# A change to a kernel

A Trainium2 kernel in Tile for eight cores. Each change is traced through the code before it is run; then its result is given, and at the end why.

## The inputs

From the reference program:

~~~python
D_MODEL = 1024
BATCH = 1
SEQ = 1024
DEPTH = 1
N_HEADS = 8
HEAD_DIM = 64
ATTN_WIDTH = N_HEADS * HEAD_DIM
IDX_HEADS = 8
IDX_DIM = 64
TOPK_MAX = 256
Q_BLOCK = 64
POOL_WIDTH = D_MODEL - ATTN_WIDTH
POOL_WINDOWS = (2, 4, 8, 16)
N_POOL_GROUPS = len(POOL_WINDOWS)
POOL_GROUP_DIM = POOL_WIDTH // N_POOL_GROUPS
D_FF = -(-8 * D_MODEL // (3 * 256)) * 256
ROPE_THETA = 10000.0
LN_EPS = 1e-5
ALPHA = (2.0 * DEPTH) ** 0.25
BETA = (8.0 * DEPTH) ** -0.25
N_MOD = 6
IN_SPLITS = (ATTN_WIDTH, ATTN_WIDTH, ATTN_WIDTH, POOL_WIDTH,
             IDX_HEADS * IDX_DIM, IDX_DIM, IDX_HEADS)
W_IN_COLS = sum(IN_SPLITS)
kernel_name = "hymba_dsa_pool_deepnorm_adaln"
_drawn_inputs = setup_float32
def setup_float32(seed: int = 0) -> dict:
    key = jax.random.key(0)
    ks = jax.random.split(key, 16)
    f32 = jnp.float32
    x = jax.random.normal(ks[0], (BATCH, SEQ, D_MODEL), f32)
    c = jax.random.normal(ks[1], (BATCH, D_MODEL), f32)
    w_mod = jax.random.normal(ks[2], (DEPTH, D_MODEL, N_MOD * D_MODEL), f32) * (0.5 * D_MODEL ** -0.5)
    b_mod = 0.02 * jax.random.normal(ks[3], (DEPTH, N_MOD * D_MODEL), f32)
    col_scale = np.concatenate([
        np.full(ATTN_WIDTH, 1.0), np.full(ATTN_WIDTH, 1.0),
        np.full(ATTN_WIDTH, BETA), np.full(POOL_WIDTH, BETA),
        np.full(IDX_HEADS * IDX_DIM, 1.0), np.full(IDX_DIM, 1.0), np.full(IDX_HEADS, 1.0)
    ]).astype(np.float32) * (D_MODEL ** -0.5)
    w_in = jax.random.normal(ks[4], (DEPTH, D_MODEL, W_IN_COLS), f32) * jnp.asarray(col_scale)
    w_pool = jax.random.normal(ks[5], (DEPTH, N_POOL_GROUPS, POOL_GROUP_DIM, POOL_GROUP_DIM), f32) * (POOL_GROUP_DIM ** -0.5)
    pool_scale = 1.0 + 0.1 * jax.random.normal(ks[6], (DEPTH, POOL_WIDTH), f32)
    w_o = jax.random.normal(ks[7], (DEPTH, D_MODEL, D_MODEL), f32) * (BETA * D_MODEL ** -0.5)
    ln1_g = 1.0 + 0.02 * jax.random.normal(ks[8], (DEPTH, D_MODEL), f32)
    ln1_b = 0.02 * jax.random.normal(ks[9], (DEPTH, D_MODEL), f32)
    w_gate = jax.random.normal(ks[10], (DEPTH, D_MODEL, D_FF), f32) * (D_MODEL ** -0.5)
    w_up = jax.random.normal(ks[11], (DEPTH, D_MODEL, D_FF), f32) * (BETA * D_MODEL ** -0.5)
    w_down = jax.random.normal(ks[12], (DEPTH, D_FF, D_MODEL), f32) * (BETA * D_FF ** -0.5)
    ln2_g = 1.0 + 0.02 * jax.random.normal(ks[13], (DEPTH, D_MODEL), f32)
    ln2_b = 0.02 * jax.random.normal(ks[14], (DEPTH, D_MODEL), f32)
    return {"x": x, "c": c, "w_mod": w_mod, "b_mod": b_mod, "w_in": w_in,
            "w_pool": w_pool, "pool_scale": pool_scale, "w_o": w_o,
            "ln1_g": ln1_g, "ln1_b": ln1_b, "w_gate": w_gate, "w_up": w_up,
            "w_down": w_down, "ln2_g": ln2_g, "ln2_b": ln2_b}
def setup_float32(seed=0):
    import zlib
    import numpy as np
    out = dict(_drawn_inputs(seed))
    spreads = {}
    factors = {'b_mod': 8.0,
     'pool_scale': 8.0,
     'ln1_g': 8.841,
     'ln1_b': 8.357,
     'ln2_g': 7.54,
     'ln2_b': 7.87}
    for name, (base, spread) in spreads.items():
        noise = np.random.default_rng([zlib.crc32(name.encode()), seed]).standard_normal(out[name].shape)
        drawn = base * np.exp(spread * noise) if base else spread * noise
        out[name] = __import__('jax').numpy.asarray(drawn.astype(out[name].dtype))
    for name, factor in factors.items():
        out[name] = (out[name] * factor).astype(out[name].dtype)
    return out
def setup_inputs():
    return {k: jnp.asarray(v).astype(jnp.bfloat16) for k, v in setup_float32(0).items()}
~~~

## The kernel

This version passes the check below.

~~~python
import numpy as np
import ml_dtypes
import concourse.bass as bass
from concourse import mybir
from concourse.libnrt import PhysicalAddress, get_dma_mask_from_physical, logical_to_physical_core_id
from concourse.kernels.custom_comms.operand import DstId, remote_transfer
from statistics import NormalDist
from contextlib import ExitStack, contextmanager
BF = mybir.dt.bfloat16
F32 = mybir.dt.float32
I16 = mybir.dt.int16
I32 = mybir.dt.int32
A = mybir.AluOpType
AF = mybir.ActivationFunctionType
AX = mybir.AxisListType
ET = mybir.EngineType
RG = [list(range(8))]
ALPHA = 2.0 ** 0.25
EPS = 1e-5
WINS = (2, 4, 8, 16)
BW = 8192
NIT = 8
def input_shard_spec():
    return {}
def _tables():
    bf = ml_dtypes.bfloat16
    pool = np.zeros((8, 128, 2, 512), np.float32)
    cap = np.zeros((8, 128, 1024), np.float32)
    csT = np.zeros((8, 128, 2, 128), np.float32)
    row = np.zeros((8, 128, 5), np.float32)
    nd = NormalDist()
    inv = 10000.0 ** (-np.arange(0, 64, 2) / 64.0)
    for r in range(8):
        tok = np.array([128 * j + 16 * r + i for j in range(8) for i in range(16)])
        prev = tok - 16
        for g, w in enumerate(WINS):
            for a in range(128):
                t = tok[a]
                cnt = min(t + 1, w)
                d = t - tok
                pool[r, :, 0, g * 128 + a] = ((d >= 0) & (d < w)) / cnt - (d == 0)
                d = t - prev
                pool[r, :, 1, g * 128 + a] = ((d >= 0) & (d < w) & (prev >= 0) & (d <= 16) & (tok // 128 == t // 128)) / cnt
        pool[r, :, 0, :] *= np.tile((tok[:, None] // 128 == tok[None, :] // 128), (1, 4))
        cap[r] = np.where(np.arange(1024)[None, :] <= tok[:, None], 32768.0, -32768.0)
        ang = tok[None, :] * inv[np.arange(128) % 32][:, None]
        csT[r, :, 0, :] = np.cos(ang)
        csT[r, :, 1, :] = np.sin(ang)
        for a, t in enumerate(tok):
            n = t + 1
            row[r, a, 0] = nd.inv_cdf(1 - min(256, 0.995 * n) / n) if n > 256 else 0.0
            row[r, a, 1] = 1.0 if n > 256 else 0.0
            row[r, a, 2] = 0.0 if n > 256 else -32768.0
            row[r, a, 4] = 1.0 / (8000.0 if 256 < n < 266 else 16000.0 if 256 < n < 292 else 32000.0)
            row[r, a, 3] = 0.0 if n > 256 else 2048.0
    rot = np.zeros((128, 128), np.float32)
    for m in range(128):
        b, d = m // 64 * 64, m % 64
        if d < 32:
            rot[b + d + 32, m] = -1.0
        else:
            rot[b + d - 32, m] = 1.0
    ident = np.zeros((128, 2, 128), np.float32)
    ident[:, 0] = np.eye(128)
    ident[:, 1] = rot
    i24 = np.tile(np.arange(1, 25, dtype=np.float32)[None, None], (8, 128, 1))
    return (pool.astype(bf), cap.astype(bf), csT.astype(bf), ident.astype(bf),
            np.concatenate([row, i24], 2).astype(np.float32))
def kernel(tc, ins, outs):
    nc = tc.nc
    t_pool, t_cap, t_cs, t_id, t_row = _tables()
    T_pool = nc.inline_tensor(t_pool, name="t_pool")
    T_cap = nc.inline_tensor(t_cap, name="t_cap")
    T_cs = nc.inline_tensor(t_cs, name="t_cs")
    T_id = nc.inline_tensor(t_id, name="t_id")
    T_row = nc.inline_tensor(t_row, name="t_row")
    x_d = ins["x"][0]
    wmod_d = ins["w_mod"][0].rearrange("(k p) n -> p k n", p=128)
    win_d = ins["w_in"][0].rearrange("(k p) n -> p k n", p=128)
    ld = nc.sync.dma_start
    la = nc.scalar.dma_start
    mm = nc.tensor.matmul
    V, S, G = nc.vector, nc.scalar, nc.gpsimd
    st = ExitStack()
    with st:
        P = st.enter_context(tc.sbuf_pool(name="P", bufs=1))
        ps = st.enter_context(tc.psum_pool(name="ps", bufs=1))
        st.enter_context(tc.manual_schedule(engines={ET.PE, ET.Activation, ET.DVE, ET.Pool, ET.SP}))
        def bank(shape=(128, 512), dt=F32):
            return ps.tile(list(shape), dt, name="mm", tag="mm", bufs=5)
        def w8(name, shape):
            return P.tile(list(shape), BF, name=name, tag="W8", bufs=9)
        def t_(name, shape, dt=BF, **kw):
            return P.tile(list(shape), dt, name=name, **kw)
        cT = t_("cT", [128, 8])
        la(out=cT[:], in_=ins["c"][0].rearrange("(k p) -> p k", p=128))
        ident = t_("ident", [128, 2, 128])
        w_ia = t_("w_ia", [128, 8, 584], tag="wia", bufs=1)
        for k in range(2):
            la(out=w_ia[:, k, :], in_=win_d[:, k, 2048:2632])
        la(out=ident[:], in_=T_id[:, :, :])
        pid = nc.sync.partition_id()
        def wm_tile(n):
            return P.tile([128, 8, 256], BF, name=n, tag="wm", bufs=2)
        brow = t_("brow", [1, 3, 256])
        hb = pid % 2
        goff = pid * 256 + 2048 + (pid // 4) * 2048
        def ld_mod(t, i, off):
            for k in range(0, 8, 2):
                ld(out=t[:, k:k + 2, :], in_=wmod_d[:, k:k + 2, bass.ds(off, 256)])
            ld(out=brow[:, i, :], in_=ins["b_mod"][0:1, bass.ds(off, 256)])
        def ld_win(t, c0, n=512):
            for k in range(8):
                ld(out=t[:, k, :], in_=win_d[:, k, c0:c0 + n])
        wmA = wm_tile("wmA")
        ld_mod(wmA, 0, pid * 256)
        x_own = t_("x_own", [128, 1024])
        xj = x_d.rearrange("(j q) d -> j q d", q=128)
        for k in range(2):
            ld(out=x_own[:, 512 * k:512 * k + 512], in_=xj[:, bass.ds(pid * 16, 16), 512 * k:512 * k + 512])
        cs = t_("cs", [128, 2, 128])
        for k in range(2, 8):
            ld(out=w_ia[:, k, :], in_=win_d[:, k, 2048:2632])
        ld(out=cs[:], in_=T_cs[bass.ds(pid, 1), :, :, :].rearrange("o p a b -> (o p) a b"))
        w_k, w_v, w_q, w_u = [w8(n, (128, 8, 512)) for n in ("w_k", "w_v", "w_q", "w_u")]
        ld_win(w_k, 512)
        rowt = t_("rowt", [128, 29], F32)
        ld(out=rowt[:], in_=T_row[bass.ds(pid, 1), :, :].rearrange("o p a -> (o p) a"))
        cap = t_("cap", [128, 1024], tag="e6", bufs=1)
        wmG = wm_tile("wmG")
        ld_mod(wmG, 1, goff)
        for k in range(2):
            ld(out=cap[:, 512 * k:512 * k + 512], in_=T_cap[bass.ds(pid, 1), :, 512 * k:512 * k + 512].rearrange("o p a -> (o p) a"))
        ld_win(w_q, 0)
        wo = t_("wo", [128, 8, 1024])
        wo_d = ins["w_o"][0].rearrange("(k p) n -> p k n", p=128)
        def ld_wo(ks, by_half):
            for a, b in [(a, b) for a in (range(2) if by_half else ks) for b in (ks if by_half else range(2))]:
                for k, s in (((b, a) if by_half else (a, b)),):
                    ld(out=wo[:, k, 512 * s:512 * s + 512], in_=wo_d[:, k, 512 * s:512 * s + 512])
        x_prev = t_("x_prev", [128, 1024], tag="e2", bufs=1)
        xo = x_d[112:1008, :].rearrange("(j q) d -> j q d", q=128)
        ptab = t_("ptab", [128, 2, 512], tag="e3", bufs=1)
        for k in range(2):
            c = slice(512 * k, 512 * k + 512)
            ld(out=x_prev[0:16, c], in_=x_d[bass.ds(((pid + 7) % 8) * 16, 16), c])
            ld(out=x_prev[16:128, c], in_=xo[:, bass.ds(pid * 16, 16), c])
            ld(out=ptab[:, k, :], in_=T_pool[bass.ds(pid, 1), :, k, :].rearrange("o p b -> (o p) b"))
        ld_win(w_v, 1024)
        wpool = t_("wpool", [128, 4, 128])
        psc = t_("psc", [128, 4])
        gTb = t_("gTb", [128, 2, 8])
        gb = t_("gb", [128, 4, 1024])
        wmB = wm_tile("wmB")
        ld_mod(wmB, 2, pid * 256 + 3072)
        ld(out=psc[:], in_=ins["pool_scale"][0].rearrange("(g d) -> d g", d=128))
        ld_win(w_u, 1536)
        ld(out=wpool[:], in_=ins["w_pool"][0].rearrange("g c d -> c g d"))
        ld_wo((4, 5, 6, 7), True)
        ld_wo((0, 1, 2, 3), False)
        for i, n in enumerate(("ln1_g", "ln1_b")):
            ld(out=gTb[:, i, :], in_=ins[n][0].rearrange("(k p) -> p k", p=128))
        kA = w8("kA", (128, 8, 4, 128))
        hp = w8("hp", (128, 8, 512))
        wgd = ins["w_gate"][0].rearrange("(k p) n -> p k n", p=128)
        wud = ins["w_up"][0].rearrange("(k p) n -> p k n", p=128)
        wdd = ins["w_down"][0].rearrange("(m p) n -> p m n", p=128)
        NT = (4, 4, 3)
        wg, wu, wd = [], [], []
        def ld_ffn():
            for i, n in enumerate(NT):
                wg.append(w8(f"wg{i}", (128, 8, 128 * n)))
                wu.append(w8(f"wu{i}", (128, 8, 128 * n)))
                for t, d in ((wg[i], wgd), (wu[i], wud)):
                    w = 1 if i < 2 else 2
                    for k in range(0, 8, w):
                        ld(out=t[:, k:k + w, :], in_=d[:, k:k + w, bass.ds(hb * 1408 + 512 * i, 128 * n)])
                if i == 0:
                    for e, nm in enumerate(("ln1_g", "ln1_b")):
                        ld(out=gb[:, e, :], in_=ins[nm][0:1, :].broadcast_to([128, 1024]))
            for i, n in enumerate(NT):
                wd.append(w8(f"wd{i}", (128, n, 1024)))
                for m in range(n):
                    ld(out=wd[i][:, m, :], in_=wdd[:, bass.ds(hb * 11 + 4 * i + m, 1), :].rearrange("p o n -> p (o n)"))
            for i, n in enumerate(("ln2_g", "ln2_b")):
                ld(out=gb[:, 2 + i, :], in_=ins[n][0:1, :].broadcast_to([128, 1024]))
        @contextmanager
        def gather(dst, src, pat, **sizes):
            with tc.collective(replica_groups=RG, shared_outs=[dst], sems=1) as cc:
                (rs,) = cc.sems
                n = cc.remote_dma_broadcast_einops(dst, src, remote_sem=rs, repeat=pat, sizes=sizes or None)
                yield
                cc.wait_inc(rs, n, acquire=[dst])
        def allgather(dst, src, pat, **sizes):
            with gather(dst, src, pat, **sizes):
                pass
        konst = t_("konst", [128, 2], F32)
        epst = konst[:, 0:1]
        G.memset(epst, EPS / ALPHA ** 2)
        zw = t_("zw", [128, 512], tag="rl", bufs=4)
        G.memset(zw[:], 0.0)
        hp5 = konst[:, 1:2]
        G.memset(hp5, 0.5)
        good = t_("good", [128, 12])
        gdf = t_("gdf", [128, 12], F32)
        one9 = t_("one9", [128, 1])
        G.memset(one9[:], 1.0)
        one1 = t_("one1", [1, 128])
        G.memset(one1[:], 1.0)
        ridx = t_("ridx", [128, 1024], F32)
        iqZ = t_("iqZ", [128, 8, 128], tag="e1", bufs=1)
        iqB = t_("iqB", [128, 4, 128])
        dgB = t_("dgB", [128, 4, 128])
        for z in (iqZ, iqB, dgB):
            G.memset(z[:], 0.0)
        G.iota(ridx[:], pattern=[[-1, 1024]], base=1024, channel_multiplier=0, allow_small_or_imprecise_dtypes=True)
        pT = P.tile([128, 8, 8, 128], BF, name="pT", tag="big16")
        for j in range(1, 8):
            G.memset(pT[:, j, :, 0:16 * j], 0.0)
        vA = t_("vA", [128, 8, 8, 65])
        vn = t_("vn", [128, 8, 65])
        G.memset(vn[:, :, 64:65], 1.0)
        sc = t_("sc", [128, 3, 8], F32)
        scb = t_("scb", [128, 8])
        S.activation(out=sc[:, 0, :], in_=cT[:], func=AF.Exp, scale=-1.0)
        V.tensor_scalar(out=sc[:, 1, :], in0=sc[:, 0, :], scalar1=1.0, scalar2=None, op0=A.add)
        V.reciprocal(out=sc[:, 2, :], in_=sc[:, 1, :])
        V.tensor_tensor(out=scb[:], in0=sc[:, 2, :], in1=cT[:], op=A.mult)
        scbb = t_("scbb", [128, 8, 128])
        def warm(n):
            pz = bank()
            for _ in range(n):
                mm(pz[:], lhsT=zw[:, 0:128], rhs=zw[:], start=True, stop=True)
        def mod_cols(w, i, dst, ev):
            pm = bank()
            mod_mm(w, i, pm)
            mine = t_(f"mine{i}", [128, 2], F32)
            ev(mine[:], pm[:, 0:2])
            allgather(dst[:], mine[:], "R p f -> S p R f")
        def mod_mm(w, i, pm):
            for c in range(2):
                for k in range(8):
                    mm(pm[:, c:c + 1], lhsT=w[:, k, 128 * c:128 * c + 128], rhs=scb[:, k:k + 1], start=k == 0, stop=False)
                mm(pm[:, c:c + 1], lhsT=brow[:, i, 128 * c:128 * c + 128], rhs=one1[:, 0:1], start=False, stop=True)
        S.copy(scbb[:], scb[:].unsqueeze(2).broadcast_to([128, 8, 128]))
        warm(9)
        modT = t_("modT", [128, 8, 2], F32)
        mod_cols(wmA, 0, modT, V.tensor_copy)
        mT = modT[:].rearrange("p r c -> p (r c)")
        warm(3)
        ptr = [ps.tile([128, 1024], BF, name="ptr", tag="tr"), bank((128, 1024), BF)]
        for a in range(2):
            for k in range(4):
                nc.tensor.transpose(ptr[a][:, 128 * k:128 * k + 128], x_own[:, 512 * a + 128 * k:512 * a + 128 * k + 128], ident[:, 0, :])
        warm(4)
        s1p = t_("s1p", [128, 8], F32)
        V.tensor_scalar(out=s1p[:], in0=mT[:, 8:16], scalar1=1.0, scalar2=None, op0=A.add)
        hT = t_("hT", [128, 8, 128], tag="e5", bufs=1)
        for k in range(4):
            V.tensor_scalar(out=hT[:, k, :], in0=ptr[0][:, 128 * k:128 * k + 128], scalar1=s1p[:, k:k + 1], scalar2=mT[:, k:k + 1], op0=A.mult, op1=A.add)
            S.activation(out=hT[:, 4 + k, :], in_=ptr[1][:, 128 * k:128 * k + 128], func=AF.Identity, scale=s1p[:, 4 + k:5 + k], bias=mT[:, 4 + k:5 + k])
        ikw = t_("ikw", [128, 8, 2, 64], tag="e0", bufs=1)
        for k in range(0, 8, 2):
            V.tensor_copy(ikw[:, k:k + 2, :, :], w_ia[:, k:k + 2, 512:576].unsqueeze(2).broadcast_to([128, 2, 2, 64]))
        def proj(wf, ntile, nm):
            pq = bank()
            for m in range(ntile):
                for k in range(8):
                    mm(pq[:, 128 * m:128 * m + 128], lhsT=wf(k, m), rhs=hT[:, k, :], start=k == 0, stop=k == 7)
            n = 128 * ntile
            raw = t_(nm + "_raw", [128, ntile, 128], tag="raw", bufs=2)
            S.copy(raw[:].rearrange("p m t -> p (m t)"), pq[:, :n])
            return raw
        def rot(raw, ntile):
            pr = bank()
            mm(pr[:, :128 * ntile], lhsT=ident[:, 1, :], rhs=raw[:].rearrange("p m t -> p (m t)"), start=True, stop=True)
            return pr[:, :128 * ntile].rearrange("p (m t) -> p m t", t=128)
        def combine(E, raw, pr, ntile, nm, dst):
            t1 = t_(nm + "_t1", [128, ntile, 128], tag="rt1", bufs=2)
            t2 = t_(nm + "_t2", [128, ntile, 128], tag="rt2", bufs=2)
            E.tensor_tensor(out=t1[:], in0=raw[:], in1=cs[:, 0:1, :].broadcast_to([128, ntile, 128]), op=A.mult)
            E.tensor_tensor(out=t2[:], in0=pr, in1=cs[:, 1:2, :].broadcast_to([128, ntile, 128]), op=A.mult)
            E.tensor_tensor(out=dst[:], in0=t1[:], in1=t2[:], op=A.add)
        cnt = t_("cnt", [128, 9], F32)
        G.memset(cnt[:, 0:1], 2048.0)
        stt = t_("stt", [128, NIT, NIT + 1], F32)
        steps = [BW / 4.0 / 2.0 ** i for i in range(NIT)]
        for i in range(NIT):
            G.memset(stt[:, i, 0:1], -sum(steps[:i + 1]) if i < NIT - 1 else -sum(steps[:i]))
            G.memset(stt[:, :, i + 1], 2.0 * steps[i])
        ikT = t_("ikT", [128, 1, 128])
        ik_raw = proj(lambda k, m: ikw[:, k, :, :].rearrange("p a d -> p (a d)"), 1, "ik")
        pqi2 = [bank((128, 256)) for _ in range(2)]
        def iq_tiles(ms):
            for m in ms:
                for k in range(8):
                    mm(pqi2[m // 2][:, 128 * (m % 2):128 * (m % 2) + 128], lhsT=w_ia[:, k, 128 * m:128 * m + 128], rhs=hT[:, k, :], start=k == 0, stop=k == 7)
        iq_tiles((0,))
        ik_pr = rot(ik_raw, 1)
        combine(V, ik_raw, ik_pr, 1, "ik", ikT)
        ikA = t_("ikA", [128, 8, 128], tag="e7", bufs=1)
        allgather(ikA[:], ikT[:, 0, :], "R p f -> S p R f")
        iq_tiles((1,))
        iq_raw = t_("iq_raw", [128, 4, 128], tag="raw", bufs=2)
        iqv = iqZ[:].rearrange("p (m a) t -> p m a t", a=2)
        def iq_copy(c):
            S.copy(iq_raw[:, 2 * c:2 * c + 2, :].rearrange("p m t -> p (m t)"), pqi2[c][:])
        def iq_finish(c):
            m0 = 2 * c
            pr = bank((128, 256))
            mm(pr[:], lhsT=ident[:, 1, :], rhs=iq_raw[:, m0:m0 + 2, :].rearrange("p m t -> p (m t)"), start=True, stop=True)
            t1 = t_(f"iqt1{c}", [128, 2, 128], tag="rt1", bufs=2)
            t2 = t_(f"iqt2{c}", [128, 2, 128], tag="rt2", bufs=2)
            V.tensor_tensor(out=t1[:], in0=iq_raw[:, m0:m0 + 2, :], in1=cs[:, 0:1, :].broadcast_to([128, 2, 128]), op=A.mult)
            V.tensor_tensor(out=t2[:], in0=pr[:].rearrange("p (m t) -> p m t", t=128), in1=cs[:, 1:2, :].broadcast_to([128, 2, 128]), op=A.mult)
            for a in range(2):
                p = slice(64 * a, 64 * a + 64)
                V.tensor_tensor(out=iqv[p, m0:m0 + 2, a, :], in0=t1[p, :, :], in1=t2[p, :, :], op=A.add)
            for a in range(2):
                p = slice(64 * a, 64 * a + 64)
                S.copy(iqB[p, m0:m0 + 2, 64 * a:64 * a + 64], iqv[p, m0:m0 + 2, a, 64:128])
        pw = bank()
        iw = t_("iw", [128, 8], F32)
        iwL = t_("iwL", [64, 8], F32)
        dg = t_("dg", [128, 8, 128], tag="e4", bufs=1)
        iq_copy(0)
        iq_tiles((2,))
        iq_finish(0)
        iq_tiles((3,))
        iq_copy(1)
        for k in range(8):
            mm(pw[:, 0:8], lhsT=hT[:, k, :], rhs=w_ia[:, k, 576:584], start=k == 0, stop=k == 7)
        for k in range(8):
            mm(pw[0:64, 8:16], lhsT=hT[:, k, 64:128], rhs=w_ia[:, k, 576:584], start=k == 0, stop=k == 7)
        V.tensor_scalar(out=iw[:], in0=pw[:, 0:8], scalar1=1.0 / (8.0 * 8.0 ** 0.5), scalar2=None, op0=A.mult)
        V.tensor_scalar(out=iwL[:], in0=pw[0:64, 8:16], scalar1=1.0 / (8.0 * 8.0 ** 0.5), scalar2=None, op0=A.mult)
        def diag(E, h):
            E.tensor_scalar(out=dg[:, h, :], in0=ident[:, 0, :], scalar1=iw[:, h:h + 1], scalar2=None, op0=A.mult)
        def diagB(E, m):
            E.tensor_scalar(out=dgB[0:64, m, 64:128], in0=ident[0:64, 0, 0:64], scalar1=iwL[:, 2 * m:2 * m + 1], scalar2=None, op0=A.mult)
            E.tensor_scalar(out=dgB[64:128, m, 64:128], in0=ident[64:128, 0, 64:128], scalar1=iw[64:128, 2 * m + 1:2 * m + 2], scalar2=None, op0=A.mult)
        for h in range(3):
            diag(V, h)
        for h in range(3, 8):
            diag(G, h)
        for m in range(4):
            diagB(G, m)
        kT = t_("kT", [128, 4, 128])
        iq_finish(1)
        sc0 = ps.tile([128, 512], F32, name="sc0", tag="big", bufs=2)
        sc1 = ps.tile([128, 512], F32, name="sc1", tag="big", bufs=2)
        ikV = ikA[:].rearrange("p r (j i) -> p j r i", i=16)
        tk = t_("tk", [128, 46], F32)
        c1 = lambda i: tk[:, i:i + 1]
        bst = t_("bst", [128, 8], F32)
        rls = {}
        seq = [(0, h) for h in range(8)] + [(1, m) for m in range(4)]
        def qk(n):
            s, h = seq[n]
            pl = bank()
            mm(pl[:], lhsT=(iqB if s else iqZ)[:, h, :], rhs=ikV[:, 4 * s:4 * s + 4, :, :], start=True, stop=True)
            rl = t_("rl", [128, 512], tag="rl", bufs=4)
            if n % 2 == 0 or n == 11:
                S.activation(out=rl[:], in_=pl[:], func=AF.Relu)
            else:
                V.tensor_scalar(out=rl[:], in0=pl[:], scalar1=0.0, scalar2=None, op0=A.max)
            rls[n] = rl
        def acc(n):
            s, h = seq[n]
            mm((sc1 if s else sc0)[:], lhsT=(dgB if s else dg)[:, h, :], rhs=rls[n][:], start=h == 0, stop=h == (3 if s else 7))
        def gate_rows():
            pg = bank()
            for k in range(8):
                mm(pg[:, 0:256], lhsT=scbb[:, k, :], rhs=wmG[:, k, :], start=k == 0, stop=False)
            mm(pg[:, 0:256], lhsT=one1[:], rhs=brow[:, 1, :], start=False, stop=True)
            S.mul(gm[:], pg[:, 0:256], 1.0 / ALPHA)
        gm = t_("gm", [128, 256])
        gates = t_("gates", [128, 8, 256])
        gv = gates[:].rearrange("p r c -> p (r c)")
        kAr = t_("kAr", [128, 4, 8, 128])
        kV = kA[:].rearrange("p r m (j i) -> p m j r i", i=16)
        qT = t_("qT", [128, 4, 128])
        LAG = 3
        def score_steps(r):
            for n in r:
                qk(n)
                if n >= LAG:
                    acc(n - LAG)
                if n == 2:
                    yield
                if n == 10:
                    V.tensor_reduce(out=c1(0), in_=sc0[:], axis=AX.X, op=A.max, apply_absolute_value=True)
                    V.bn_stats(out=bst[:, 0:6], in_=sc0[:])
                    V.bn_aggr(out=tk[:, 2:4], in_=bst[:, 0:6])
                    V.tensor_scalar(out=c1(0), in0=c1(0), scalar1=1e-30, scalar2=None, op0=A.max)
        for _ in score_steps(range(4)):
            k_raw = proj(lambda k, m: w_k[:, k, 128 * m:128 * m + 128], 4, "k")
        list(score_steps(range(4, 5)))
        k_pr = rot(k_raw, 4)
        k_prs = t_("k_prs", [128, 4, 128], tag="prs", bufs=1)
        S.copy(k_prs[:], k_pr)
        combine(G, k_raw, k_prs[:], 4, "k", kT)
        with gather(kA[:], kT[:], "R p m t -> S p R m t"):
            list(score_steps(range(5, 12)))
            for n in range(12 - LAG, 12):
                acc(n)
            G.tensor_tensor(out=c1(9), in0=c1(3), in1=hp5, op=A.pow)
            q_raw = proj(lambda k, m: w_q[:, k, 128 * m:128 * m + 128], 4, "q")
            gate_rows()
            q_pr = rot(q_raw, 4)
            q_prs = t_("q_prs", [128, 4, 128], tag="prs", bufs=1)
            S.copy(q_prs[:], q_pr)
            V.tensor_reduce(out=c1(1), in_=sc1[:], axis=AX.X, op=A.max, apply_absolute_value=True)
            V.scalar_tensor_tensor(out=c1(5), in0=c1(1), scalar=c1(0), in1=rowt[:, 4:5], op0=A.max, op1=A.mult)
            V.reciprocal(out=c1(6), in_=c1(5))
            u = t_("u", [128, 1024], I16)
            cand = t_("cand", [128, 9], F32)
            gs = t_("gs", [128, 9], F32)
            g16 = t_("g16", [128, 1], I16)
            for a, z in enumerate((sc0, sc1)):
                c = slice(512 * a, 512 * a + 512)
                V.scalar_tensor_tensor(out=u[:, c], in0=z[:], scalar=c1(6), in1=cap[:, c], op0=A.mult, op1=A.min)
            G.tensor_scalar(out=c1(10), in0=c1(9), scalar1=rowt[:, 0:1], scalar2=c1(2), op0=A.mult, op1=A.add)
            G.tensor_scalar(out=c1(11), in0=c1(10), scalar1=c1(6), scalar2=-32000.0 + BW / 2, op0=A.mult, op1=A.max)
            G.tensor_scalar(out=g16[:], in0=c1(11), scalar1=32000.0 - BW / 2, scalar2=None, op0=A.min)
            G.tensor_copy(cand[:, 0:1], g16[:])
            G.tensor_scalar(out=stt[:, :, 0], in0=stt[:, :, 0], scalar1=cand[:, 0:1], scalar2=None, op0=A.add)
            G.tensor_scalar(out=c1(12), in0=cand[:, 0:1], scalar1=-BW / 2, scalar2=rowt[:, 1:2], op0=A.add, op1=A.mult)
            G.tensor_scalar(out=c1(34), in0=c1(12), scalar1=rowt[:, 2:3], scalar2=-1024.0, op0=A.add, op1=A.mult)
            combine(G, q_raw, q_prs[:], 4, "q", qT)
        with gather(gates[:], gm[:], "R p f -> S p R f"):
            ww = t_("ww", [128, 1024], F32, tag="f4", bufs=2)
            S.activation(out=ww[:], in_=u[:], func=AF.Relu, scale=1024.0, bias=c1(34))
            for j in range(8):
                G.tensor_copy(kAr[:, :, j, :].rearrange("p m (r i) -> p m r i", i=16), kV[:, :, j, :, :])
                if j == 2:
                    G.tensor_tensor(out=ww[:], in0=ww[:], in1=ridx[:], op=A.add)
        def expo(j):
            nq = 128 - 16 * j
            for g in range(2):
                pl = bank()
                for hh in range(4):
                    o = 64 * g
                    mm(pl[:, hh * nq:(hh + 1) * nq], lhsT=kAr[o:o + 64, hh, j, :], rhs=qT[o:o + 64, hh, 16 * j:128], start=True, stop=True)
                S.activation(out=pT[:, j, 4 * g:4 * g + 4, 16 * j:128], in_=pl[:, 0:4 * nq].rearrange("p (h t) -> p h t", h=4), func=AF.Exp, scale=0.125)
        def pooled(k):
            pp = bank()
            mm(pp[:], lhsT=x_own[:, 128 * k:128 * k + 128], rhs=ptab[:, 0, :], start=True, stop=False)
            mm(pp[:], lhsT=x_prev[:, 128 * k:128 * k + 128], rhs=ptab[:, 1, :], start=False, stop=True)
            S.activation(out=hp[:, k, :], in_=pp[:], func=AF.Copy, scale=s1p[:, k:k + 1])
        modB = t_("modB", [128, 8, 2], F32)
        mineB = t_("mine2", [128, 2], F32)
        def mod_b():
            pm = bank()
            mod_mm(wmB, 2, pm)
            S.copy(mineB[:], pm[:, 0:2])
        for j in range(8):
            pooled(j)
            if j == 4:
                mod_b()
            if j == 5:
                pv_ = ps.tile([128, 512], F32, name="pv", tag="big", bufs=2)
                for k in range(8):
                    mm(pv_[:], lhsT=hT[:, k, :], rhs=w_v[:, k, :], start=k == 0, stop=k == 7)
        S.copy(vn[:, :, 0:64], pv_[:].rearrange("p (h d) -> p h d", h=8))
        def scale_wo(E, ks):
            for k in ks:
                E.tensor_tensor(out=wo[:, k, :], in0=wo[:, k, :], in1=gv[:, 0:1024], op=A.mult)
        with gather(vA[:].rearrange("p j h d -> p j (h d)"), vn[:].rearrange("p h d -> p (h d)"), "R (j i) c -> S (R i) j c", j=8, i=16):
            pass
        scale_wo(G, (0,))
        with gather(modB[:], mineB[:], "R p f -> S p R f"):
            scale_wo(G, (1,))
        pgc = ps.tile([128, 8, 128], BF, name="pgc", tag="tr")
        for k in range(8):
            nc.tensor.transpose(pgc[:, k, :], gv[:, 128 * k:128 * k + 128], ident[:, 0, :])
        puT = t_("puT", [128, 4, 128], tag="rl", bufs=4)
        pscf = t_("pscf", [128, 4], F32)
        catT = t_("catT", [128, 8, 128], tag="e7", bufs=1)
        mixP = t_("mixP", [128, 8, 128], tag="e5", bufs=1)
        def mix_mm(c, pmx):
            for b in range(4):
                nb_ = 4 * c + b
                for m in (4, 5, 6, 7):
                    mm(pmx[:, 128 * b:128 * b + 128], lhsT=wo[:, m, 128 * nb_:128 * nb_ + 128], rhs=catT[:, m, :], start=m == 4, stop=m == 7)
            return pmx
        def mix_ev(c, pmx):
            for b in range(4):
                nb_ = 4 * c + b
                S.activation(out=mixP[:, nb_, :], in_=pmx[:, 128 * b:128 * b + 128], func=AF.Copy, scale=gcol[:, nb_:nb_ + 1])
        pu = ps.tile([128, 512], F32, name="pu", tag="big", bufs=2)
        def pool_u(gs_):
            for g in gs_:
                for k in range(8):
                    mm(pu[:, 128 * g:128 * g + 128], lhsT=w_u[:, k, 128 * g:128 * g + 128], rhs=hp[:, k, 128 * g:128 * g + 128], start=k == 0, stop=k == 7)
        gcol = t_("gcol", [128, 8], F32)
        expo(0)
        expo(1)
        S.copy(gcol[:], pgc[:, :, 0])
        S.copy(pscf[:], psc[:])
        pool_u((0, 1))
        expo(2)
        pool_u((2, 3))
        S.copy(puT[:].rearrange("p g t -> p (g t)"), pu[:])
        expo(3)
        warm(2)
        po = bank()
        for g in range(4):
            mm(po[:, 128 * g:128 * g + 128], lhsT=wpool[:, g, :], rhs=puT[:, g, :], start=True, stop=True)
        for g in range(4):
            S.activation(out=catT[:, 4 + g, :], in_=po[:, 128 * g:128 * g + 128], func=AF.Copy, scale=pscf[:, g:g + 1])
        junk = t_("junk", [128, 1024], tag="e1", bufs=1)
        for it in range(NIT):
            V.tensor_scalar(out=junk[:], in0=u[:], scalar1=cand[:, it:it + 1], scalar2=0.0, op0=A.is_ge, op1=A.add, accum_out=cnt[:, it + 1:it + 2])
            V.scalar_tensor_tensor(out=gs[:, 0:it + 2], in0=cnt[:, 0:it + 2], scalar=255.5, in1=stt[:, it, 0:it + 2], op0=A.is_ge, op1=A.mult, accum_out=cand[:, it + 1:it + 2])
        hi = cand[:, NIT:NIT + 1]
        V.scalar_tensor_tensor(out=gs[:, 0:NIT], in0=cnt[:, 1:NIT + 1], scalar=255.5, in1=cnt[:, 1:NIT + 1], op0=A.is_lt, op1=A.mult)
        zc = t_("zc", [128, 1024], F32, tag="f4", bufs=2)
        V.scalar_tensor_tensor(out=zc[:], in0=u[:], scalar=hi, in1=ww[:], op0=A.is_lt, op1=A.mult)
        V.tensor_reduce(out=c1(14), in_=gs[:, 0:NIT], axis=AX.X, op=A.max)
        cd = t_("cd", [128, 32], F32, tag="rt1", bufs=2)
        top = t_("top", [128, 24], F32, tag="rt2", bufs=2)
        zq = zc[:].rearrange("p (k f) -> p f k", f=4)
        for f in range(4):
            V.max(out=cd[:, 8 * f:8 * f + 8], in_=zq[:, f, :])
            if f == 0:
                V.tensor_scalar(out=c1(15), in0=c1(14), scalar1=-1.0, scalar2=256.0, op0=A.mult, op1=A.add)
        for f in range(3):
            V.max(out=top[:, 8 * f:8 * f + 8], in_=cd[:])
            if f == 0:
                V.tensor_reduce(out=c1(35), in_=cd[:].rearrange("p (f k) -> p f k", k=8)[:, :, 7], axis=AX.X, op=A.max)
            if f < 2:
                V.match_replace(out=cd[:], in_to_replace=top[:, 8 * f:8 * f + 8], in_values=cd[:], imm_value=0.0)
        V.scalar_tensor_tensor(out=cd[:, 0:24], in0=rowt[:, 5:29], scalar=c1(15), in1=top[:], op0=A.is_equal, op1=A.mult, accum_out=c1(32))
        V.scalar_tensor_tensor(out=c1(33), in0=c1(32), scalar=rowt[:, 1:2], in1=rowt[:, 3:4], op0=A.mult, op1=A.add)
        sel = t_("sel", [128, 1024], tag="e0", bufs=1)
        for a in range(2):
            V.tensor_scalar(out=sel[:, 512 * a:512 * a + 512], in0=ww[:, 512 * a:512 * a + 512], scalar1=c1(33), scalar2=None, op0=A.is_ge)
        ld_ffn()
        pm_ = [ps.tile([128, 512], BF, name="pm_", tag="tr"), bank((128, 512), BF)]
        for a in range(2):
            for j in range(4 * a, 4 * a + 4):
                nc.tensor.transpose(pm_[a][:, 128 * (j % 4):128 * (j % 4) + 128], sel[:, 128 * j:128 * j + 128], ident[:, 0, :])
        mT_ = t_("mT_", [128, 8, 128], tag="e4", bufs=1)
        V.tensor_copy(mT_[:, 0:4, :].rearrange("p j t -> p (j t)"), pm_[0][:])
        S.copy(mT_[:, 4:8, :].rearrange("p j t -> p (j t)"), pm_[1][:])
        expo(4)
        expo(5)
        mix0 = mix_mm(0, ps.tile([128, 512], F32, name="mix0", tag="big", bufs=2))
        expo(6)
        expo(7)
        mix_ev(0, mix0)
        for j in range(8):
            nq = 128 - 16 * j
            V.tensor_tensor(out=pT[:, j, :, 16 * j:128], in0=pT[:, j, :, 16 * j:128], in1=mT_[:, j:j + 1, 16 * j:128].broadcast_to([128, 8, nq]), op=A.mult)
            if j == 0:
                pa = [bank((128, 4, 65)) for _ in range(2)]
            for h in range(8):
                mm(pa[h // 4][:, h % 4, :], lhsT=pT[:, j, 4 * (h % 2) + h // 2, :], rhs=vA[:, j, h, :], start=j == 0 and h % 4 == 0, stop=j == 7 and h % 4 == 3)
            if j == 1:
                mix_ev(1, mix_mm(1, bank()))
        scale_wo(V, (2, 3))
        V.scalar_tensor_tensor(out=c1(36), in0=c1(35), scalar=rowt[:, 1:2], in1=c1(33), op0=A.mult, op1=A.is_le)
        V.scalar_tensor_tensor(out=good[:, 8:9], in0=c1(33), scalar=1025.0, in1=c1(36), op0=A.is_ge, op1=A.mult)
        z1 = [ps.tile([128, 512], F32, name=f"z1{a}", tag="big", bufs=2) for a in range(2)]
        def z1_rest(ss=range(2)):
            for s in ss:
                mm(z1[s][:], lhsT=ident[:, 0, :], rhs=x_own[:, 512 * s:512 * s + 512], start=True, stop=False)
                for b in range(4):
                    mm(z1[s][:, 128 * b:128 * b + 128], lhsT=mixP[:, 4 * s + b, :], rhs=ident[:, 0, :], start=False, stop=False)
        z1_rest((0,))
        rs = t_("rs", [128, 8], F32)
        at = t_("at", [128, 8, 64], tag="rl", bufs=4)
        atf = at[:].rearrange("p h d -> p (h d)")
        pc = [ps.tile([128, 256], BF, name="pc", tag="tr"), bank((128, 256), BF)]
        for g in range(2):
            V.reciprocal(out=rs[:, 4 * g:4 * g + 4], in_=pa[g][:, :, 64])
        for g in range(2):
            V.tensor_tensor(out=at[:, 4 * g:4 * g + 4, :], in0=pa[g][:, :, 0:64], in1=rs[:, 4 * g:4 * g + 4].unsqueeze(2).broadcast_to([128, 4, 64]), op=A.mult)
            for m in (2 * g, 2 * g + 1):
                nc.tensor.transpose(pc[g][:, 128 * (m % 2):128 * (m % 2) + 128], atf[:, 128 * m:128 * m + 128], ident[:, 0, :])
            (V.tensor_copy if g else S.copy)(catT[:, 2 * g:2 * g + 2, :].rearrange("p m t -> p (m t)"), pc[g][:])
        z1_rest((1,))
        G.tensor_scalar(out=gdf[:, 0:8], in0=rs[:], scalar1=1e-30, scalar2=1e25, op0=A.max, op1=A.min)
        G.tensor_tensor(out=gdf[:, 0:8], in0=gdf[:, 0:8], in1=rs[:], op=A.subtract)
        G.tensor_scalar(out=good[:, 0:8], in0=gdf[:, 0:8], scalar1=0.0, scalar2=None, op0=A.is_equal)
        mB = modB[:].rearrange("p r c -> p (r c)")
        gT = t_("gT", [128, 2, 8], F32)
        g2p = t_("g2p", [128, 8], F32)
        b2p = t_("b2p", [128, 8], F32)
        sp2 = t_("sp2", [128, 8], F32)
        G.tensor_copy(gT[:], gTb[:])
        G.tensor_scalar(out=sp2[:], in0=mB[:, 8:16], scalar1=1.0, scalar2=None, op0=A.add)
        G.tensor_tensor(out=g2p[:], in0=gT[:, 0, :], in1=sp2[:], op=A.mult)
        G.tensor_tensor(out=b2p[:], in0=gT[:, 1, :], in1=sp2[:], op=A.mult)
        G.tensor_tensor(out=b2p[:], in0=b2p[:], in1=mB[:, 0:8], op=A.add)
        def project(ms):
            for s in range(2):
                for m in ms:
                    mm(z1[s][:], lhsT=catT[:, m, :], rhs=wo[:, m, 512 * s:512 * s + 512], start=False, stop=m == 3)
        pf = bank()
        mm(pf[0:1, 0:9], lhsT=one9[:], rhs=good[:, 0:9], start=True, stop=True)
        project((0, 1, 2, 3))
        fl = t_("fl", [1, 2], F32)
        fli = t_("fli", [1, 1], I32)
        V.tensor_reduce(out=fl[:, 0:1], in_=pf[0:1, 0:9], axis=AX.X, op=A.add)
        V.tensor_scalar(out=fli[:], in0=fl[:, 0:1], scalar1=128.0 * 9 - 0.5, scalar2=None, op0=A.is_lt)
        class Stats:
            def __init__(self, z, nm):
                self.z = z
                self.bs = t_(nm + "bs", [128, len(z), 6], F32)
                self.mv = t_(nm + "mv", [128, 4], F32)
                self.mu, self.rstd = self.mv[:, 0:1], self.mv[:, 3:4]
            def moments(self):
                for s, t in enumerate(self.z):
                    V.bn_stats(out=self.bs[:, s, :], in_=t)
                V.bn_aggr(out=self.mv[:, 0:2], in_=self.bs[:])
            def root(self):
                S.activation(out=self.mv[:, 2:3], in_=self.mv[:, 1:2], func=AF.Sqrt, bias=epst)
                V.reciprocal(out=self.rstd, in_=self.mv[:, 2:3])
        l1 = Stats([z[:] for z in z1], "l1")
        bad = nc.values_load(fli[0:1, 0:1], min_val=0, max_val=1, engines=[ET.PE, ET.Activation, ET.DVE])
        l1.moments()
        warm(3)
        with tc.If(bad > 0):
            lo, cd, ct, nd = c1(40), c1(41), c1(42), c1(43)
            def bisect(src, need, bits):
                for b in bits:
                    V.tensor_scalar(out=cd, in0=lo, scalar1=2.0 ** b, scalar2=None, op0=A.add)
                    V.tensor_scalar(out=junk[:], in0=src, scalar1=cd, scalar2=0.0, op0=A.is_ge, op1=A.add, accum_out=ct)
                    V.tensor_scalar(out=ct, in0=ct, scalar1=need, scalar2=2.0 ** b, op0=A.is_ge, op1=A.mult)
                    V.tensor_tensor(out=lo, in0=lo, in1=ct, op=A.add)
            V.memset(lo, -32768.0)
            bisect(u[:], 256.0, range(15, -1, -1))
            V.tensor_scalar(out=junk[:], in0=u[:], scalar1=lo, scalar2=0.0, op0=A.is_gt, op1=A.add, accum_out=ct)
            V.tensor_scalar(out=nd, in0=ct, scalar1=-1.0, scalar2=256.0, op0=A.mult, op1=A.add)
            V.tensor_scalar(out=sel[:], in0=u[:], scalar1=lo, scalar2=None, op0=A.is_gt)
            V.scalar_tensor_tensor(out=zc[:], in0=u[:], scalar=lo, in1=ridx[:], op0=A.is_equal, op1=A.mult)
            V.memset(lo, 0.0)
            bisect(zc[:], nd, range(10, -1, -1))
            V.scalar_tensor_tensor(out=sel[:], in0=zc[:], scalar=lo, in1=sel[:], op0=A.is_ge, op1=A.add)
            V.scalar_tensor_tensor(out=sel[:], in0=cap[:], scalar=0.0, in1=sel[:], op0=A.is_gt, op1=A.mult)
            V.tensor_scalar(out=ww[:], in0=sel[:], scalar1=1.0, scalar2=1.0e30, op0=A.subtract, op1=A.mult)
            for h in range(8):
                o = 64 * (h % 2)
                for a in range(2):
                    pl = bank()
                    mm(pl[:], lhsT=qT[o:o + 64, h // 2, :], rhs=kAr[o:o + 64, h // 2, 4 * a:4 * a + 4, :].rearrange("p j t -> p (j t)"), start=True, stop=True)
                    V.tensor_tensor(out=zc[:, 512 * a:512 * a + 512], in0=pl[:], in1=ww[:, 512 * a:512 * a + 512], op=A.add)
                V.tensor_reduce(out=c1(44), in_=zc[:], axis=AX.X, op=A.max)
                V.tensor_scalar(out=c1(45), in0=c1(44), scalar1=-0.125, scalar2=None, op0=A.mult)
                S.activation(out=junk[:], in_=zc[:], func=AF.Exp, scale=0.125, bias=c1(45))
                pj = ps.tile([128, 1024], BF, name="pj", tag="tr")
                for j in range(8):
                    nc.tensor.transpose(pj[:, 128 * j:128 * j + 128], junk[:, 128 * j:128 * j + 128], ident[:, 0, :])
                S.copy(mT_[:].rearrange("p j t -> p (j t)"), pj[:])
                ph = bank((128, 65))
                for j in range(8):
                    mm(ph[:], lhsT=mT_[:, j, :], rhs=vA[:, j, h, :], start=j == 0, stop=j == 7)
                V.reciprocal(out=rs[:, h:h + 1], in_=ph[:, 64:65])
                V.tensor_scalar(out=at[:, h, :], in0=ph[:, 0:64], scalar1=rs[:, h:h + 1], scalar2=None, op0=A.mult)
            pj = ps.tile([128, 1024], BF, name="pj", tag="tr")
            for m in range(4):
                nc.tensor.transpose(pj[:, 128 * m:128 * m + 128], atf[:, 128 * m:128 * m + 128], ident[:, 0, :])
            S.copy(catT[:, 0:4, :].rearrange("p m t -> p (m t)"), pj[:, 0:512])
            z1_rest()
            project((0, 1, 2, 3))
            l1.moments()
        warm(3)
        S.activation(out=pscf[:, 0:1], in_=hp5, func=AF.Sqrt)
        l1.root()
        mu, rstd = l1.mu, l1.rstd
        nb = t_("nb", [128, 1], F32)
        V.scalar_tensor_tensor(out=nb[:], in0=mu, scalar=-1.0, in1=rstd, op0=A.mult, op1=A.mult)
        n1 = [t_(f"n1_{q}", [128, 256]) for q in range(4)]
        h2T = t_("h2T", [128, 8, 128], tag="e3", bufs=1)
        for q in range(2):
            c = slice(256 * q, 256 * q + 256)
            S.activation(out=n1[2 + q][:], in_=z1[1][:, c], func=AF.Identity, bias=nb[:], scale=rstd)
            V.tensor_scalar(out=n1[q][:], in0=z1[0][:, c], scalar1=mu, scalar2=rstd, op0=A.subtract, op1=A.mult)
        pn = [ps.tile([128, 256], BF, name="pn", tag="tr")] + [bank((128, 256), BF) for _ in range(3)]
        p7 = bank((128, 128), BF)
        for q in (0, 2, 1, 3):
            for e in range(2):
                nc.tensor.transpose(p7[:] if (q, e) == (3, 1) else pn[q][:, 128 * e:128 * e + 128], n1[q][:, 128 * e:128 * e + 128], ident[:, 0, :])
        for k in (0, 4, 1, 5, 2, 6, 3, 7):
            src = p7[:] if k == 7 else pn[k // 2][:, 128 * (k % 2):128 * (k % 2) + 128]
            if 3 < k < 7:
                S.activation(out=h2T[:, k, :], in_=src, func=AF.Identity, scale=g2p[:, k:k + 1], bias=b2p[:, k:k + 1])
            else:
                V.tensor_scalar(out=h2T[:, k, :], in0=src, scalar1=g2p[:, k:k + 1], scalar2=b2p[:, k:k + 1], op0=A.mult, op1=A.add)
        S.activation(out=pscf[:, 0:1], in_=hp5, func=AF.Silu)
        h2P = t_("h2P", [128, 8, 128], tag="e5", bufs=1)
        part_t = t_("part", [128, 2, 512], tag="e1", bufs=1)
        part = [part_t[:, a, :] for a in range(2)]
        al = P.tile([128, 4, 8, 256], BF, name="al", tag="big16")
        r1f = t_("r1f", [128, 1024], F32, tag="f4", bufs=2)
        r1 = t_("r1", [128, 1024], tag="e6", bufs=1)
        def route(arm, q):
            me = arm.logical
            base = me - me % 8
            src = arm.pa.phys
            dst = logical_to_physical_core_id(base + q, arm.node_id_4, trn_type="TRN2")
            m = get_dma_mask_from_physical(src, dst) if src != dst else 0xffff
            l = [e for e in range(16) if m >> e & 1][:8]
            assert len(l) == 8
            p = PhysicalAddress.from_phys(dst)
            return DstId(rid=p.rid, pnc=p.pnc), sum(1 << e for e in l)
        with tc.collective(replica_groups=RG, shared_outs=[h2P[:], part_t[:], al[:]], sems=8) as cc:
            hand = cc.remote_sem_update_broadcast(cc.sems[7]).ins
            def to_peer(src, dst, sem):
                for arm in tc.SwitchCoreId([ET.Pool]):
                    d, mask = route(arm, (arm.logical % 8) ^ 1)
                    cc.remote_dma_fused([remote_transfer(dst_ids=[d], dma_engine_mask=mask, remote_sem=sem.sem, src=src, dst=dst)])
            to_peer(h2T[:], h2P[:], cc.sems[0])
            hids = t_("hids", [128, 2, 11, 128], tag="wia", bufs=1)
            def gate_up(who, i):
                h2 = (h2T, h2P)[who]
                hid = hids[:, who, :, :]
                n = NT[i]
                pgt = bank()
                put = bank()
                if who == 0 and i == 0:
                    for k in (0, 4, 1, 5, 2, 6, 3, 7):
                        for m in range(n):
                            mm(pgt[:, 128 * m:128 * m + 128], lhsT=wg[i][:, k, 128 * m:128 * m + 128], rhs=h2[:, k, :], start=k == 0 and m == 0, stop=k == 7 and m == n - 1)
                else:
                    for m in range(n):
                        for k in range(8):
                            mm(pgt[:, 128 * m:128 * m + 128], lhsT=wg[i][:, k, 128 * m:128 * m + 128], rhs=h2[:, k, :], start=k == 0, stop=k == 7)
                for m in range(n):
                    for k in range(8):
                        mm(put[:, 128 * m:128 * m + 128], lhsT=wu[i][:, k, 128 * m:128 * m + 128], rhs=h2[:, k, :], start=k == 0, stop=k == 7)
                sg = t_("sg", [128, 512], tag="raw", bufs=2)
                S.activation(out=sg[:, 0:128 * n], in_=pgt[:, 0:128 * n], func=AF.Silu)
                V.tensor_tensor(out=hid[:, 4 * i:4 * i + n, :].rearrange("p m t -> p (m t)"), in0=put[:, 0:128 * n], in1=sg[:, 0:128 * n], op=A.mult)
                if who == 0 and i == 0:
                    for s in range(2):
                        c = slice(512 * s, 512 * s + 512)
                        V.scalar_tensor_tensor(out=r1f[:, c], in0=z1[s][:], scalar=mu, in1=gb[:, 0, c], op0=A.subtract, op1=A.mult)
                        V.scalar_tensor_tensor(out=r1f[:, c], in0=r1f[:, c], scalar=rstd, in1=gb[:, 1, c], op0=A.mult, op1=A.add)
                for d in {(0, 1): (0,), (1, 1): (1,), (1, 2): (2,)}.get((who, i), ()):
                    V.tensor_tensor(out=wd[d][:], in0=wd[d][:], in1=gv[:, 1024:2048].unsqueeze(1).broadcast_to([128, NT[d], 1024]), op=A.mult)
            for who, i in ((0, 0), (1, 0), (0, 1), (1, 1), (1, 2), (0, 2)):
                if (who, i) == (1, 0):
                    cc.wait_inc(cc.sems[0], 8, acquire=[h2P[:]])
                gate_up(who, i)
            S.activation(out=pscf[:, 0:1], in_=hp5, func=AF.Sqrt)
            hid0, hid1 = hids[:, 0, :, :], hids[:, 1, :, :]
            for s in range(2):
                pp = bank()
                for m in range(11):
                    mm(pp[:], lhsT=hid1[:, m, :], rhs=wd[m // 4][:, m % 4, 512 * s:512 * s + 512], start=m == 0, stop=m == 10)
                mypart = t_(f"mypart{s}", [128, 512], tag="rl", bufs=4)
                S.copy(mypart[:], pp[:])
                to_peer(mypart[:], part[s], cc.sems[1 if s == 0 else 6])
            z2 = [ps.tile([128, 512], F32, name=f"z2{a}", tag="big", bufs=2) for a in range(2)]
            z2[1] = z2[1][:, 0:256]
            z2 = [z2[0][:], z2[1], bank((128, 256))[:]]
            zq2 = [z2[0][:, 0:256], z2[0][:, 256:512], z2[1], z2[2]]
            for s in range(2):
                cc.wait_inc(cc.sems[1 if s == 0 else 6], 8, acquire=[part[s]])
                c = slice(512 * s, 512 * s + 512)
                V.tensor_tensor(out=r1[:, c], in0=r1f[:, c], in1=part[s], op=A.add)
            for z, o in zip(z2, (0, 512, 768)):
                c = slice(o, o + z.shape[1])
                for m in range(11):
                    mm(z, lhsT=hid0[:, m, :], rhs=wd[m // 4][:, m % 4, c], start=m == 0, stop=False)
                mm(z, lhsT=ident[:, 0, :], rhs=r1[:, c], start=False, stop=True)
            l2 = Stats(z2, "l2")
            l2.moments()
            l2.root()
            mu2, rstd2 = l2.mu, l2.rstd
            y1 = t_("ytmp", [128, 1024], F32, tag="f4", bufs=2)
            y = [t_(f"y{q}", [128, 256], tag="rl", bufs=4) for q in range(4)]
            for q in range(4):
                c = slice(256 * q, 256 * q + 256)
                V.scalar_tensor_tensor(out=y1[:, c], in0=zq2[q], scalar=mu2, in1=gb[:, 2, c], op0=A.subtract, op1=A.mult)
                V.scalar_tensor_tensor(out=y[q][:], in0=y1[:, c], scalar=rstd2, in1=gb[:, 3, c], op0=A.mult, op1=A.add)
            od = outs[0][0].rearrange("(j p) d -> p j d", p=128)
            oj = outs[0][0].rearrange("(j p) d -> j p d", p=128)
            for arm in tc.SwitchCoreId([ET.Pool, ET.SP]):
                d, mask = route(arm, 0)
                rr = 16 * (arm.logical % 8)
                def arrived(q):
                    cc.wait_inc(cc.sems[2 + q], 56, acquire=[al[:, q, :, :]])
                    ld(out=od[16:128, :, 256 * q:256 * q + 256], in_=al[16:128, q, :, :])
                for q in range(4):
                    if rr == 0:
                        ld(out=oj[:, 0:16, 256 * q:256 * q + 256], in_=y[q][:])
                        if q > 0:
                            arrived(q - 1)
                    else:
                        cc.remote_dma_fused([remote_transfer(dst_ids=[d], dma_engine_mask=1 << e, remote_sem=cc.sems[2 + q].sem, src=y[q][16 * j:16 * j + 16, :], dst=al[rr:rr + 16, q, j, :])
                                             for j, e in enumerate(x for x in range(16) if mask >> x & 1)])
                if rr == 0:
                    arrived(3)
            cc.wait_inc(cc.sems[7], hand.remote_sem_inc(), acquire=[al[:]])
~~~

## The check

Each version is built for the chip and then run in the instruction-level simulator with its race detector on. The run must end, and the outputs must be finite and agree with the reference within bounds. A version can fail by a data race, a semaphore race, a deadlock, NaN or inf, wrong values, a read of memory that it has not written, or a refusal by the build. The simulator fills memory that was never written with NaN and refuses most reads of bytes that still belong to an earlier tile. Tile gives a tile its slot at its first write; tiles of one tag take their slots in the order in which the code first writes them, while other ready work may be reordered; a deadlock over slots is found when the kernel is built.

## Change 1, to the kernel above

~~~diff
--- before.py
+++ after.py
@@ -471,6 +471,8 @@
         scale_wo(G, (0,))
         with gather(modB[:], mineB[:], "R p f -> S p R f"):
             scale_wo(G, (1,))
+        V.scalar_tensor_tensor(out=c1(36), in0=c1(35), scalar=rowt[:, 1:2], in1=c1(33), op0=A.mult, op1=A.is_le)
+        V.scalar_tensor_tensor(out=good[:, 8:9], in0=c1(33), scalar=1025.0, in1=c1(36), op0=A.is_ge, op1=A.mult)
         pgc = ps.tile([128, 8, 128], BF, name="pgc", tag="tr")
         for k in range(8):
             nc.tensor.transpose(pgc[:, k, :], gv[:, 128 * k:128 * k + 128], ident[:, 0, :])
@@ -507,8 +509,6 @@
         po = bank()
         for g in range(4):
             mm(po[:, 128 * g:128 * g + 128], lhsT=wpool[:, g, :], rhs=puT[:, g, :], start=True, stop=True)
-        for g in range(4):
-            S.activation(out=catT[:, 4 + g, :], in_=po[:, 128 * g:128 * g + 128], func=AF.Copy, scale=pscf[:, g:g + 1])
         junk = t_("junk", [128, 1024], tag="e1", bufs=1)
         for it in range(NIT):
             V.tensor_scalar(out=junk[:], in0=u[:], scalar1=cand[:, it:it + 1], scalar2=0.0, op0=A.is_ge, op1=A.add, accum_out=cnt[:, it + 1:it + 2])
@@ -536,6 +536,7 @@
         sel = t_("sel", [128, 1024], tag="e0", bufs=1)
         for a in range(2):
             V.tensor_scalar(out=sel[:, 512 * a:512 * a + 512], in0=ww[:, 512 * a:512 * a + 512], scalar1=c1(33), scalar2=None, op0=A.is_ge)
+        V.tensor_tensor(out=catT[:, 4:8, :], in0=po[:].rearrange("p (g t) -> p g t", t=128), in1=pscf[:].unsqueeze(2).broadcast_to([128, 4, 128]), op=A.mult)
         ld_ffn()
         pm_ = [ps.tile([128, 512], BF, name="pm_", tag="tr"), bank((128, 512), BF)]
         for a in range(2):
@@ -543,8 +544,8 @@
                 nc.tensor.transpose(pm_[a][:, 128 * (j % 4):128 * (j % 4) + 128], sel[:, 128 * j:128 * j + 128], ident[:, 0, :])
         mT_ = t_("mT_", [128, 8, 128], tag="e4", bufs=1)
         V.tensor_copy(mT_[:, 0:4, :].rearrange("p j t -> p (j t)"), pm_[0][:])
+        expo(4)
         S.copy(mT_[:, 4:8, :].rearrange("p j t -> p (j t)"), pm_[1][:])
-        expo(4)
         expo(5)
         mix0 = mix_mm(0, ps.tile([128, 512], F32, name="mix0", tag="big", bufs=2))
         expo(6)
@@ -560,8 +561,6 @@
             if j == 1:
                 mix_ev(1, mix_mm(1, bank()))
         scale_wo(V, (2, 3))
-        V.scalar_tensor_tensor(out=c1(36), in0=c1(35), scalar=rowt[:, 1:2], in1=c1(33), op0=A.mult, op1=A.is_le)
-        V.scalar_tensor_tensor(out=good[:, 8:9], in0=c1(33), scalar=1025.0, in1=c1(36), op0=A.is_ge, op1=A.mult)
         z1 = [ps.tile([128, 512], F32, name=f"z1{a}", tag="big", bufs=2) for a in range(2)]
         def z1_rest(ss=range(2)):
             for s in ss:
~~~

### Trace

1. Hunks in order.
- Hunk 1 adds two `V.scalar_tensor_tensor` after the `modB` gather: they read `c1(35)`, `c1(33)`, `rowt`, and write `c1(36)` and `good[:, 8:9]`.
- Hunk 2 drops four `S.activation` evacuations of `po` into `catT[:, 4:8, :]`.
- Hunk 3 adds one `V.tensor_tensor` after `sel` with the same target, reading PSUM `po` (tag mm, bufs 5) and `pscf` broadcast.
- Hunk 4 swaps `expo(4)` with the `S.copy` into `mT_[:, 4:8]`.
- Hunk 5 drops the two late `V.scalar_tensor_tensor`.

2. Hunk 1: who writes `c1(35)` and `c1(33)` before the new read? `tk = t_("tk", [128, 46], F32)` is an untagged tile of pool `P`, so its columns start unwritten. Writers so far in program order: `c1(0)`, `tk[:, 2:4]`, `c1(9)`, `c1(1)`, `c1(5)`, `c1(6)`, `c1(10)`, `c1(11)`, `c1(12)`, `c1(34)`. No memset covers `tk`. Column 35 is written by `V.tensor_reduce(out=c1(35), in_=cd[:]...` inside the `for f in range(3)` loop, and column 33 by `V.scalar_tensor_tensor(out=c1(33), in0=c1(32), ...`. Both lines come after `for it in range(NIT)`, well below the new place.

3. Could scheduling put the writers first? Dependencies follow the traced program order: a read traced before a write becomes a write-after-read edge, so the writer waits for the reader. Besides, `tc.manual_schedule(engines={... ET.DVE ...})` names the DVE, and all four instructions are on V; program order on that queue puts the reads first. Reordering cannot rescue it.

4. What does the first new instruction meet? `in0=c1(35)`, `scalar=rowt[:, 1:2]`, `in1=c1(33)`. `rowt` was loaded. Columns 35 and 33 hold bytes never written by any instruction, which the simulator fills with NaN. Could the build see it instead? The tile itself has its slot, since columns 0, 2 and 3 were written earlier; only these columns are missing, so slot allocation has nothing to refuse on the printed lines. The run therefore reaches a read of unwritten memory, on every core.

5. Would it be reported as a read of unwritten memory, as NaN, or as wrong values? If the arithmetic went on, NaN times `rowt` compared `is_le` with NaN would give 0, and `c1(33) >= 1025` would give 0; `good[:, 8:9]` would be 0, finite. Then `fl` would be at most 1024 against `128.0 * 9 - 0.5` = 1151.5, `fli` 1, and the `tc.If(bad > 0)` branch would recompute the exact path. The outputs could thus even be right. But the check fails a version by a read of memory it has not written, and that occurs at the first of these reads, before any consequence.

6. Hunk 3: is the new operand legal? `po` is F32 [128,512], viewed [128,4,128]; `pscf` [128,4] F32 unsqueezed and broadcast to [128,4,128]. One tensor input is PSUM, the other SBUF, so the Trainium skill's PSUM page limit of one PSUM input for a VectorE instruction is kept. Output bf16 in SBUF. `pscf` is written by `S.copy(pscf[:], psc[:])`. Values equal the former per-g scale.

7. Does holding `po` longer block the mm ring of 5? Between `po` and its new reader, the printed lines request no mm bank: the V search uses none. The next `bank()` is in `pm_`, after the new line. So no cycle. `catT[:, 4:8]` is first read in `mix_mm(0, ...)` after `expo(5)`, later than the new write.

8. Hunk 4: `expo(4)` takes two mm banks while `pm_[1]` waits for its copy. The swap's own tiles are `pm_[1]` and two `pl`, three of five; each `pl` frees on its S `Exp`, and earlier ones are freed by earlier Exp. The transposes feeding `pm_[1]` precede on PE. `mT_[:, 4:8]` is read at j=4, after the copy. No wait is circular.

9. Hunk 5: the removed pair was the only place that ran after `c1(33)` and `c1(35)`; nothing rewrites `good[:, 8:9]` later, and `pf` reads `good[:, 0:9]`. Consistent with step 5.

10. Forecast: hunks 2 to 4 hold. The hoisted guard reads `c1(35)` and `c1(33)` before their only writers on the same in-order queue, certain on every schedule and core. The first failure is expected to be a read of unwritten memory; NaN reported under its own name is the lesser alternative.

Verdict before the run: it reads memory that it has not written, or goes out of bounds (chance of passing: 3 in 100).

### Result

The version read memory that it had not written, or went out of bounds.

~~~text
concourse.bass_interp.WorkerFailure: Worker process crashed during simulation: 1 (exit code 1), 2 (exit code 1), 3 (exit code 1), 4 (exit code 1), 5 (exit code 1), 6 (exit code 1), 7 (exit code 1), 8 (exit code 1)
Worker 1 raised RuntimeError: Attempt to read data for sbuf tensor tk_468 (id: 67) accessed memory that's uninitialized
(The other workers' errors are in this exception's `raised`, and on stderr.)
~~~

## Trying a fix

Steps 2 to 4 of the trace found this fault: the message's `tk_468` is the tile `tk`, whose columns `c1(35)` and `c1(33)` the hoisted guard reads before `V.tensor_reduce` and the later `V.scalar_tensor_tensor` write them. The pair has to follow both writers; directly after the one of `c1(33)` is the earliest such place.

~~~diff
--- before.py
+++ after.py
@@ -472,6 +472,4 @@
         with gather(modB[:], mineB[:], "R p f -> S p R f"):
             scale_wo(G, (1,))
-        V.scalar_tensor_tensor(out=c1(36), in0=c1(35), scalar=rowt[:, 1:2], in1=c1(33), op0=A.mult, op1=A.is_le)
-        V.scalar_tensor_tensor(out=good[:, 8:9], in0=c1(33), scalar=1025.0, in1=c1(36), op0=A.is_ge, op1=A.mult)
         pgc = ps.tile([128, 8, 128], BF, name="pgc", tag="tr")
         for k in range(8):
@@ -534,4 +532,6 @@
         V.scalar_tensor_tensor(out=cd[:, 0:24], in0=rowt[:, 5:29], scalar=c1(15), in1=top[:], op0=A.is_equal, op1=A.mult, accum_out=c1(32))
         V.scalar_tensor_tensor(out=c1(33), in0=c1(32), scalar=rowt[:, 1:2], in1=rowt[:, 3:4], op0=A.mult, op1=A.add)
+        V.scalar_tensor_tensor(out=c1(36), in0=c1(35), scalar=rowt[:, 1:2], in1=c1(33), op0=A.mult, op1=A.is_le)
+        V.scalar_tensor_tensor(out=good[:, 8:9], in0=c1(33), scalar=1025.0, in1=c1(36), op0=A.is_ge, op1=A.mult)
         sel = t_("sel", [128, 1024], tag="e0", bufs=1)
         for a in range(2):
~~~

Both columns are then written before the guard on the same queue, and `good[:, 8:9]` still precedes its reader `pf`. No tile or slot is added. The remaining risk is a fault that the first one hid: the single `V.tensor_tensor` out of `po`, with `pscf` broadcast, or `expo(4)` ahead of the copy out of `pm_[1]`. The swapped instructions themselves use three of five `mm` banks, and the shapes agree, so a pass is likely. Chance of passing: 93 in 100.

The patched version passed the check.

The pass confirms that the guard pair can stand directly after the writer of `c1(33)`, with hunks 2 to 4 kept; no run tested those hunks alone, and the patched version was not run on a chip. The patch cures the fault. It gives up the place right after the `modB` gather, but the pair still issues earlier than before the change. Directly after the two `sel` comparisons would serve too.

## Why change 1 failed

The rule that a read of memory the version has not written fails comes from the check's text, and it holds per column, not per tile. Before the change the pair stood after `scale_wo(V, (2, 3))`, below both writers on the DVE's queue, and that place was its protection. Column 35 or 33 is likely the one reported, since the pair's first instruction itself writes column 36.

On a chip the result could be harmed (not run): the guard would test stale bytes, unrelated to this selection. `good[:, 8:9]` could come out 1 where `c1(33)` later falls short of 1025 or `c1(35)` breaks the bound, so the exact path under `tc.If(bad > 0)` could be skipped.

The trace in hindsight. The forecast was right. Steps 2 to 4 decided it. Step 9 says "the removed pair was the only place that ran after `c1(33)` and `c1(35)`", but the `sel` comparison also reads `c1(33)` after its writer, and many later instructions follow it; what holds is that no other line writes `good[:, 8:9]`. The result settles step 5's doubt over how the fault is reported. The failing version was built, so the build accepted the edits of steps 6 to 8 and found no deadlock over slots; the patched version keeps those edits, so they pass together in the simulator.

To carry over. When a change hoists an instruction that reads single columns of a shared scratch tile, look up the first writer of each column read; a tile already written elsewhere proves nothing for the column.
